# A change to a kernel

A Trainium2 kernel in raw Bass. Each change is traced through the code before it is run; then its result is given, and at the end why.

## The inputs

From the reference program:

~~~python
D_MODEL = 1024
BATCH = 1
SEQ = 512
DEPTH = 1
GRID_W = 64
CTX_LEN = 256
HG_HEADS = 4
HG_DK = 128
HG_DV = 128
HG_KEY = HG_HEADS * HG_DK
HG_VAL = HG_HEADS * HG_DV
HG_CHUNK = 64
ATT_HEADS = 8
ATT_KV_HEADS = 2
ATT_HEAD_DIM = 64
ATT_GROUPS = ATT_HEADS // ATT_KV_HEADS
ATT_Q = ATT_HEADS * ATT_HEAD_DIM
ATT_KV = ATT_KV_HEADS * ATT_HEAD_DIM
Q_BLOCK = 128
ROPE_AXIS_DIM = ATT_HEAD_DIM // 2
ROPE_THETA = 10000.0
N_EXPERTS = 16
EC_CAPACITY_FACTOR = 2
EXPERT_FF = 1024
IN_SPLITS = (HG_KEY, HG_KEY, HG_KEY, HG_VAL, HG_VAL, ATT_Q, ATT_KV, ATT_KV, D_MODEL, D_MODEL)
IN_COLS = 3 * HG_KEY + 2 * HG_VAL + ATT_Q + 2 * ATT_KV + 2 * D_MODEL
N_MOD = 6
NORM_EPS = 1e-6
HEAD_DIM = 64
N_ATTN_HEADS = 8
N_KV_GROUPS = 2
HEADS_PER_GROUP = N_ATTN_HEADS // N_KV_GROUPS
ATTN_WIDTH = N_ATTN_HEADS * HEAD_DIM
CONV_WIDTH = D_MODEL - ATTN_WIDTH
KV_WIDTH = N_KV_GROUPS * HEAD_DIM
N_BRANCH = 3
CMP_BLOCK = 32
CMP_STRIDE = 16
CMP_HIDDEN = 4 * HEAD_DIM
SEL_BLOCK = 64
WINDOW = 512
def setup_inputs(seed=0):
    out = dict(first_inputs(seed))
    for name, value in second_inputs(seed + 1).items():
        if name != "x":
            out[name + "_2"] = value
    return out
def setup_inputs(seed=0):
    import zlib
    import numpy as np
    out = dict(_drawn_inputs(seed))
    spreads = {}
    factors = {'ctx': 4.917,
     'b_mod': 3.23,
     'hg_norm_g': 3.653,
     'q_norm_g': 8.0,
     'k_norm_g': 8.0,
     'g_mix_norm_2': 3.026,
     'g_q_2': 8.0,
     'g_k_2': 8.0,
     'b_cmp1_2': 8.0,
     'b_cmp2_2': 30.916,
     'g_out_2': 4.507,
     'g_ffn_norm_2': 4.195}
    for name, (base, spread) in spreads.items():
        noise = np.random.default_rng([zlib.crc32(name.encode()), seed]).standard_normal(out[name].shape)
        drawn = base * np.exp(spread * noise) if base else spread * noise
        out[name] = __import__('jax').numpy.asarray(drawn.astype(out[name].dtype))
    for name, factor in factors.items():
        out[name] = (out[name] * factor).astype(out[name].dtype)
    return out
~~~

## The kernel

This version passes the check below. Parts that the changes do not touch are left out, as marked.

~~~python
import itertools
from contextlib import ExitStack
import numpy as np
import concourse.bass as bass
from concourse import mybir
F32 = mybir.dt.float32
F32R = mybir.dt.float32r
U8 = mybir.dt.uint8
U32 = mybir.dt.uint32
ALU = mybir.AluOpType
ACT = mybir.ActivationFunctionType
AX = mybir.AxisListType.X
# ... lines 13 to 22 left out
class Signal:
    def __init__(self, sem):
        self.sem, self.n, self.at, self.known, self.total = sem, 0, {}, False, 0
    def up(self, key=None):
        self.n += 1
        if key is not None:
            assert self.at.get(key, self.n) == self.n, key
            self.at[key] = self.n
        return 1
# ... lines 32 to 56 left out
class Ring:
    FIRST = (0, 6, 2, 0, 4, 3)
    ONCE = {7: "gathered", 15: "gathered", 19: "mixed"}
    def __init__(self, tensor, sems, units, more, once):
# ... lines 61 to 63 left out
        self.slots, self.value, self.before, self.free = [], [], [], {}
# ... lines 65 to 67 left out
        for i, (name, sources, k, width) in enumerate(units):
# ... lines 69 to 71 left out
            elif k == 2:
# ... lines 73 to 118 left out
def weight_units(d):
# ... lines 120 to 143 left out
    u += [(("conv", s), *cols(w2, 1304 + 512 * s, 512)) for s in range(3)]
# ... lines 145 to 162 left out
def program(nc, d, out):
# ... lines 164 to 166 left out
    CONST, KEEP, HT, DYN, END = 16384, 18720, 28448, 34592, 53144
# ... lines 168 to 252 left out
    wc2, cmk = m9.take("wc2", [128, 2, 2, 64]), m9.take("cmk", [128, 4, 32])
# ... lines 254 to 261 left out
    cp = Area(nc, KEEP + 2048, KEEP + 3072).take("cp", [128, 8, 4, 32])
# ... lines 263 to 303 left out
    def bank(key):
        b, n = where.get(key, (0, 2))
# ... lines 306 to 328 left out
    pe_sel, act_sel, dve_sel = signal("pe_sel"), signal("act_sel"), signal("dve_sel")
# ... lines 330 to 355 left out
    sec_chunks += col_chunks(("conv",), lambda u: ("conv", u), 12, 4)
# ... lines 357 to 364 left out
    def parts(wR, chunks, n):
        _, _, ks, cs, _ = chunks[n]
        a, b = ks.stop - ks.start, cs.stop - cs.start
# ... lines 368 to 376 left out
    def pe(T):
# ... lines 378 to 433 left out
        def qkv():
            four, bs = Banks(0, 4), []
            def chunk(n, tiles):
                w = parts(wS, first_chunks, n)
                for i in tiles:
# ... lines 439 to 446 left out
                    elif i == 3:
# ... lines 448 to 502 left out
        def attention(pool, last):
            T.wait_ge(*act_in["qT", 3])
            def scores(u):
# ... lines 506 to 527 left out
            yield from attention_order(scores, lambda n: None, turn_p, values)
# ... lines 529 to 609 left out
        def combine(pool, q):
# ... lines 611 to 637 left out
            for l in range(len(LEVELS)):
# ... lines 639 to 648 left out
                elif l < 6:
# ... lines 650 to 727 left out
        def mix():
# ... lines 729 to 735 left out
            for n, (key, *_) in list(enumerate(mix_chunks))[4:]:
# ... lines 737 to 745 left out
                elif key[0] == "wb":
# ... lines 747 to 856 left out
        def second():
# ... lines 858 to 876 left out
            def compress2():
                T.wait_ge(*act_sel["hdn"])
                T.wait_ge(s_k2, 64)
                for v in range(2):
                    b = pool.take(T, ("kc", v), dve_sel["kc", v])
# ... lines 882 to 885 left out
            def compress3():
# ... lines 887 to 892 left out
                T.wait_ge(*dve_sel["kcn"])
                turn(b[:, 0:32], kcm[0:32, 0, :], 32).then_inc(pe_sel.sem, pe_sel.up("kcT"))
            for n, (key, *_) in enumerate(sec_chunks):
# ... lines 896 to 910 left out
                elif key[0] == "conv":
                    chunk_tile(pool, key, wR2, sec_chunks, n, (lambda t, k: hR2[:, t, k, :]), range(8), dve_sec["conv", key[1]])
                    if 7 <= key[1] < 11:
                        (hidden, compress1, compress2, compress3)[key[1] - 7]()
                else:
                    name, kk = key
                    cs = sec_chunks[n][3]
# ... lines 918 to 921 left out
                    for i in range(4):
                        for k in range(2):
                            for j, (s, t) in enumerate(TERMS):
                                mm = T.matmul(bs[i][:, 0:cs.stop - cs.start], hR2[:, s, kk + k, 128 * i:128 * i + 128],
# ... lines 926 to 930 left out
        def select():
# ... lines 932 to 941 left out
            def scores(m):
# ... lines 943 to 955 left out
                mm.then_inc(pe_sel.sem, pe_sel.up(("s", m)))
            def conv_sum():
                b = pool.take(T, "vc2", act_sel["rinv"])
                T.wait_ge(*pool_sec["vc2"])
                T.matmul(b, ones, vsq[0], start=True, stop=True).then_inc(pe_sel.sem, pe_sel.up("vc2"))
            def c_scores():
                T.wait_ge(*act_sel["kcT"])
                b = pool.take(T, "cs", dve_sel["cs"], 2)
                for i in range(4):
                    for j in range(4):
                        for g in range(2):
                            gs, o = slice(64 * g, 64 * g + 64), 512 * g + 128 * j + 32 * i
                            mm = T.matmul(b[:, o:o + 32], q2T[gs, j, 128 * i:128 * i + 128], kcT[gs, :], start=True, stop=True)
                mm.then_inc(pe_sel.sem, pe_sel.up("cs"))
            def c_turn():
                b = pool.take(T, "cpT", dve_sel["cpT"], 2)
                T.wait_ge(*dve_sel["cp"])
                for h in range(8):
                    mm = turn(b[:, 128 * h:128 * h + 128], cp[:, h].rearrange("p i s -> p (i s)"))
                mm.then_inc(pe_sel.sem, pe_sel.up("cpT"))
            def turn2(m):
                i, js, v = sel_steps[m]
                T.wait_ge(*dve_sel["sc", m])
                for g in range(2):
                    b = pool.take(T, ("pT2", m, g), (dve_sel if v * g else act_sel)["pT", m, g])
                    for c in range(len(js) * (i + 1)):
                        mm = turn(b[:, 128 * c:128 * c + 128], p2[m % 4][:, g, 128 * c:128 * c + 128])
                    mm.then_inc(pe_sel.sem, pe_sel.up(("pT", m, g)))
            def values2(m):
                i = sel_steps[m][0]
                b = pool.take(T, ("o2", i), dve_sel["mx", i])
                T.wait_ge(*dve_sel["cpT"])
                rs = slice(32 * i, 32 * i + 32)
                for g in range(2):
                    gs = slice(64 * g, 64 * g + 64)
                    T.matmul(b[gs, :], kcm[rs, 1, gs], cpT[rs, 4 * g:4 * g + 4, :].rearrange("p j q -> p (j q)"),
                             start=True, stop=False)
                for v, vt in enumerate((ksw, kww)):
                    T.wait_ge(*act_sel["pT", m - 1 + v, 1 - v])
                    if v:
                        T.wait_ge(*dve_sel["pT", m, 1])
                    for c in range(i + 1):
                        for g in range(2):
                            mm = T.matmul(b[64 * g:64 * g + 64, :], vt[:, c, 128 + 64 * g:192 + 64 * g],
                                          pT2[v][:, c, g].rearrange("p j q -> p (j q)"), start=False,
                                          stop=(v == 1 and c == i))
                mm.then_inc(pe_sel.sem, pe_sel.up(("o", i)))
            def square2(i):
                b = pool.take(T, ("tot2", i), dve_sel["tot", i] if i else act_sel["rms2", 0])
                T.wait_ge(*act_sel["sqa", i])
# ... lines 1006 to 1012 stand in the diff
        def ffn():
            pool = Banks(0, 7)
            total = Banks(7, 8).take(T, "total3", dve_ffn["share"])
            down = {}
            for n, (key, *_) in enumerate(ffn_chunks):
                if key[0] == "wo2":
                    t = key[1]
                    chunk_tile(pool, key, wR3, ffn_chunks, n, (lambda t, k: hR3[:, t, (k + 4) % 8, :]), mix_tiles, dve_ffn["x4", t],
                               (lambda k: dve_ffn["mR", k]) if t == 0 else None)
                    if t == 4:
                        total3(total, 0)
                    if t == 7:
                        pool = Banks(0, 8)
                        for i in range(4):
                            for q in range(2):
                                if (i, q) == (1, 0):
                                    total3(total, 1)
                                if (i, q) == (2, 1):
                                    b = pool.take(T, "sum3", act_ffn["rinv"])
                                    T.wait_ge(*dve_ffn["share"])
                                    T.matmul(b, ones, tmp[:, 2, :], start=True, stop=True) \
                                        .then_inc(pe_ffn.sem, pe_ffn.up("sum3"))
                                b = pool.take(T, ("xo", i, q), act_ffn["xo", i, q])
                                for k in range(4):
                                    mm = turn(b[:, 128 * k:128 * k + 128], xT[:, 4 * q + k, 128 * i:128 * i + 128])
                                mm.then_inc(pe_ffn.sem, pe_ffn.up(("xo", i, q)))
                elif key[0] == "up":
                    r, j = key[1:]
                    chunk_tile(pool, key, wR3, ffn_chunks, n, (lambda t, k: xR3[:, t, k, :]), range(8), dve_ffn["u", r, j],
                               (lambda k: dve_ffn["h4", k]) if r + j == 0 else None)
                else:
                    r, k = key[1:]
                    if k == 0:
                        T.wait_ge(*dve_ffn["uR", r, 3])
                        down = []
                    T.wait_ge(*dve_lo[key])
                    o = parts(wR3, ffn_chunks, n)
                    for m in range(8):
                        i, q = m // 2, m % 2
                        if k == 0:
                            down.append(pool.take(T, ("down", r, m), dve_ffn["xo", r, m]))
                        for j, (s, t) in enumerate(TERMS):
                            mm = T.matmul(down[m], uR[:, r % 2, s, k, 128 * i:128 * i + 128],
                                          o[t][:, 0, 512 * q:512 * q + 512], start=(k + j == 0), stop=(k == 3 and j == 2))
                        if k == 3:
                            mm.then_inc(pe_mm.sem, pe_mm.up((key, m)))
                    if k < 3:
                        mm.then_inc(pe_mm.sem, pe_mm.up((key, 0)))
        setup()
        qkv()
# ... lines 1063 to 1075 left out
        turn_query(rest, 0)
        turn_query(rest, 1)
        next(zero)
        turn_query(rest, 2)
        turn_query(rest, 3)
        for _ in zero:
            pass
        both = attention(rest, levels)
        for q in range(3):
            weave([combine(levels, q), prepare(gates, q + 1), modulation(gates, *MODS[q])] +
                  ([head_norms()] if q == 2 else []), both, FILL[q])
        for _ in both:
            pass
        ahead = gate_tiles(rest)
        weave([combine(levels, 3), modulation(gates, *MODS[3])], ahead, (2,))
        for _ in ahead:
            pass
        W.free["scan"] = pe_scan["o", 3, 2]
        mix()
        W.free["xk"], W.free["uT"], W.free["mixed"] = pe_mix["xT", 7], dve_mix["uR", 7], pe_mix["sums", 1]
        W.free["gathered"] = s_ga, 16
        router()
        W.free["strips"] = pe_moe["aff"]
        experts()
        second()
        select()
        ffn()
    def attention_order(scores, scale, turn_p, values):
        for n in range(18):
            if n < 16:
                scores(2 * n)
            if n % 2 and n > 1:
                values(n - 2)
            yield
            if n < 16:
                scores(2 * n + 1)
            if 1 <= n < 17:
                turn_p(n - 1, 0)
            yield
            if 1 <= n < 17:
                turn_p(n - 1, 1)
            if n < 16:
                scale(n)
            yield
    def nothing(*args):
        return None
    def turned2(m, g):
        i, js, v = sel_steps[m]
        to, b = pT2[v][:, 0:i + 1, g, js[0]:js[-1] + 1, :], bank(("pT2", m, g))[:, 0:128 * len(js) * (i + 1)]
        if len(js) == 1:
            return to[:, :, 0, :], b.rearrange("p (c q) -> p c q", q=128)
# ... lines 1127 to 1133 stand in the diff
        for m in range(n_steps + 4):
            if m < n_steps:
                scores(m)
            if m == 2:
                conv_sum()
            if m - 3 in ends:
# ... lines 1140 to 1156 stand in the diff
            if m - 4 in ends:
                square2(sel_steps[m - 4][0])
    def load_rows(E, first, n, done):
        at = [0, 0]
        for i, (t, name, k) in enumerate(((0, "c", 8), (0, "c_ctx", 8), (0, "norm1_g", 8), (0, "norm2_g", 8),
                                          (0, "final_norm_g", 8), (0, "g_mix_norm_2", 8), (0, "g_out_2", 8),
                                          (0, "g_ffn_norm_2", 8), (0, "b_mod", 48), (0, "hg_norm_g", 4),
                                          (1, "hg_lb_logits", 16), (1, "conv_w_2", 12), (1, "b_cmp1_2", 4),
                                          (1, "pe_cmp_2", 32))):
            src = d[name].rearrange("(r p) -> r p", p=128)
            if first <= i < first + n and name == "g_out_2":
                E.dma_start(rows[at[t]:at[t] + 4, t, :].rearrange("j (g e) -> j g e", g=2),
                            d[name][0:512].rearrange("(g j e) -> j g e", g=2, e=64)).then_inc(done, 16)
                E.dma_start(rows[at[t] + 4:at[t] + 8, t, :], src[4:8]).then_inc(done, 16)
            elif first <= i < first + n:
                E.dma_start(rows[at[t]:at[t] + k, t, :], src).then_inc(done, 16)
            at[t] += k
    def act(A):
        def copy_hi(wR, chunks, n):
            key, unit, ks, cs, _ = chunks[n]
            A.wait_ge(*W.ready(unit))
            if n >= 2:
                A.wait_ge(*done(chunks, n - 2))
            A.copy(parts(wR, chunks, n)[0], W.view(unit)[:, ks, cs]).then_inc(act_hi.sem, act_hi.up(key))
        def inverse_root(to, src, scale, s, key, bias=None):
            A.activation(to, src, ACT.Ln, bias=eps if bias is None else bias, scale=scale).then_inc(s.sem, s.up())
            A.wait_ge(*s.last)
            A.activation(to, to, ACT.Exp, scale=-0.5).then_inc(s.sem, s.up(key))
        def setup():
            s = act_in
            A.wait_ge(*dve_in["rows0"])
            load_rows(A, 0, 8, s_rows)
            def squares(tiles, arrived):
                A.wait_ge(arrived, 16)
                for i in tiles:
                    if s.n:
                        A.wait_ge(*s.last)
                    A.activation(sqj, xt[:, i, :], ACT.Square, accum_out=ss[:, i:i + 1]).then_inc(s.sem, s.up(("ss", i)))
            def root(a, z):
                A.wait_ge(*dve_in["ms", a])
                A.activation(ss[:, a:z], ss[:, a:z], ACT.Sqrt).then_inc(s.sem, s.up(("rms", a)))
            def tokens(k):
                A.wait_ge(*pe_in["hx", k])
                A.activation(hT[:, k, 256:768], bank(("hx", k)), ACT.Identity, bias=modc[:, k, 0:1],
                             scale=A1[:, 0, k:k + 1]).then_inc(s.sem, s.up(("hx", k)))
                A.wait_ge(*dve_in["hx", k - 1])
                A.copy(hSt[:, k - 1, :], hT[:, k - 1, 256:768]).then_inc(s.sem, s.up(("hi", k - 1)))
                A.wait_ge(*act_in["hx", k])
                A.copy(hSt[:, k, :], hT[:, k, 256:768]).then_inc(s.sem, s.up(("hi", k)))
            squares(range(2, 4), s_x)
            A.wait_ge(*dve_in["colB"])
# ... lines 1208 to 1258 left out
        def attention():
            s = act_att
            def scores(u):
# ... lines 1262 to 1283 left out
            yield from attention_order(scores, scale, turn_p, values)
# ... lines 1285 to 1393 left out
        def mix():
# ... lines 1395 to 1411 left out
            def after(key):
                if key[0] == "mg":
                    branch_gate(*key[1:])
                elif key[0] == "wb":
# ... lines 1416 to 1529 left out
        def second():
# ... lines 1531 to 1534 left out
            def compress1():
                A.wait_ge(*pe_sel["hdn"])
                A.wait_ge(*dve_sec["qn", 1])
                for hh in range(2):
                    for v in range(2):
                        o = 128 * hh + 64 * v
                        b = bank("hdn")[:, o:o + 64].rearrange("p (g s) -> p g s", g=2)
                        c = A.activation(hdn[hh][:, v], b.unsqueeze(2).broadcast_to([128, 2, 4, 32]), ACT.Gelu_apprx_tanh,
# ... lines 1543 to 1545 left out
            def compress2():
                A.wait_ge(*dve_sel["ms"])
# ... lines 1548 to 1560 left out
            def after(key):
                name = {0: ("k", 0), 1: ("k", 1), 2: ("q", 0), 3: ("q", 1)}.get(key[1]) if key[0] == "conv" else None
# ... lines 1563 to 1566 left out
                if key[0] in ("kv", "q", "kw") and key[1] == 6:
                    if key[0] == "kv":
                        A.wait_ge(*dve_sec["cT"])
                    for i in range(4):
# ... lines 1571 to 1574 left out
                        elif key[0] == "q":
# ... lines 1576 to 1581 left out
                if key[0] == "conv" and key[1] >= 8:
                    (hidden, compress1, compress2, nothing)[key[1] - 8]()
                if key == ("conv", 10):
# ... lines 1585 to 1601 left out
        def select():
            s = act_sel
            for g in (pe_mm[("conv", 11), 0], act_sec.end, dve_sec.end, dve_lo[("conv", 11)]):
# ... lines 1605 to 1607 left out
                A.copy(q2T[:, :, 128 * i:128 * i + 128], bank(("q2T", i)).rearrange("p (j q) -> p j q", j=4)) \
                    .then_inc(s.sem, s.up(("q2T", i)))
            def scores(m):
                i, js, _ = sel_steps[m]
                nk = 128 * (i + 1)
                if m >= 4:
                    A.wait_ge(*pe_sel["pT", m - 4, 1])
                A.wait_ge(*dve_sel["max", m])
                for g in range(2):
                    for j in range(len(js)):
                        x = len(js) * g + j
                        c = A.activation(p2[m % 4][:, g, nk * j:nk * j + nk],
                                         bank(("s2", m))[:, 512 * g + nk * j:512 * g + nk * j + nk], ACT.Exp,
                                         bias=st2[:, m % 4, 0, x:x + 1], accum_out=st2[:, m % 4, 1, x:x + 1])
                c.then_inc(s.sem, s.up(("e", m)))
            def conv_sum():
                A.wait_ge(*pe_sel["vc2"])
                inverse_root(rinv, bank("vc2")[:, 0:512], 1.0 / 512, s, "rinv")
            def c_exp():
                A.wait_ge(*dve_sel["cd"])
                A.activation(cp[:, :, :, 0:31], cp[:, :, :, 0:31], ACT.Exp).then_inc(s.sem, s.up("ce"))
            def turn2(m):
                i, js, v = sel_steps[m]
                if i < 3 and js[0] + v == 0:
                    A.wait_ge(*pe_sel["o", i + 1])
                for g in range(2 - v):
                    A.wait_ge(*pe_sel["pT", m, g])
                    A.copy(*turned2(m, g)).then_inc(s.sem, s.up(("pT", m, g)))
            def values2(m):
                i = sel_steps[m][0]
                A.wait_ge(*pe_sel["o", i])
                if i < 2:
                    A.wait_ge(*pe_sel["tot", i + 2])
                A.activation(sq[:, i % 2, :], bank(("o2", i)), ACT.Square).then_inc(s.sem, s.up(("sqa", i)))
            def square2(i):
                if i == 0:
                    A.wait_ge(*pe_sel["tot", 0])
                    inverse_root(rinv[:, 0:128], bank(("tot2", 0))[:, 0:128], 1.0 / 512, s, ("rms2", 0))
            def drain(m):
                if m == 0:
                    A.wait_ge(*pe_sel["s", len(sel_steps) - 1])
                    A.wait_ge(*dve_sel["conv"])
                    conv_hi((4, 5))
                    A.wait_ge(*pe_sel["pT", len(sel_steps) - 3, 1])
                    copy_hi(wR3, ffn_chunks, 0)
                else:
                    conv_hi((6, 7))
                    A.wait_ge(*dve_sel["tot", 1])
                    A.activation(rinv[:, 128:512], rinv[:, 128:512], ACT.Ln).then_inc(s.sem, s.up())
                    A.wait_ge(*s.last)
                    A.activation(rinv[:, 128:512], rinv[:, 128:512], ACT.Exp, scale=-0.5).then_inc(s.sem, s.up("rinv1"))
# ... lines 1659 to 1665 stand in the diff
            for n in range(len(ffn_chunks) + 1):
                if 0 < n < len(ffn_chunks):
                    copy_hi(wR3, ffn_chunks, n)
                if n == 0:
                    A.wait_ge(*dve_sel["n2"])
                    for k in range(4):
                        A.copy(hR3[:, 0, k + 4], mixT[:, k, :]).then_inc(s.sem, s.up(("mR", k)))
                    continue
                key = ffn_chunks[n - 1][0]
                if key[0] == "wo2":
                    t = key[1]
                    A.wait_ge(*dve_ffn["x4", t])
                    if t >= 4:
                        A.wait_ge(*pe_ffn["sums", 0])
                    A.activation(squares3[t % 4], xT[:, t, :], ACT.Square).then_inc(s.sem, s.up(("sq", t)))
                    A.activation(xR3[:, 0, t], xT[:, t, :], ACT.Copy, scale=colA[:, 56 + t:57 + t]) \
                        .then_inc(s.sem, s.up(("h4", t)))
                    if t == 7:
                        A.wait_ge(*dve_ffn["mR", 7])
                        for i in range(4):
                            for q in range(2):
                                if (i, q) == (2, 0):
                                    A.wait_ge(*pe_ffn["sum3"])
                                    inverse_root(rinv, bank("sum3")[:, 0:512], 1.0 / (32 * 1024), s, "rinv")
                                A.wait_ge(*pe_ffn["xo", i, q])
                                A.copy(xo[:, i, q, :], bank(("xo", i, q))).then_inc(s.sem, s.up(("xo", i, q)))
                elif key[0] == "up":
                    r, j = key[1:]
                    A.wait_ge(*pool_ffn["u", r, j])
                    if r < 2:
                        A.wait_ge(*pe_mm[("wo2", 7), 0])
                    else:
                        A.wait_ge(*pe_mm[("down", r - 2, 3), 7])
                    A.copy(uR[:, r % 2, 0, j], tmp[:, j, :]).then_inc(s.sem, s.up(("uR", r, j)))
        setup()
        qkv()
        def head_norms():
            for h in range(2):
                yield
                A.wait_ge(*pe_scan["hn", h])
                A.activation(dg, bank(("hn", h))[:, 0:512], ACT.Ln, bias=eps, scale=1.0 / 128) \
                    .then_inc(act_scan.sem, act_scan.up(("lnh", h)))
                A.wait_ge(*act_scan.last)
                A.activation(dg, dg, ACT.Exp, scale=-0.5).then_inc(act_scan.sem, act_scan.up(("hn", h)))
                yield
                yield
                yield
                yield
        def tokens(ks):
            for k in ks:
                A.copy(hR1(0, k), hT[:, k, 256:768]).then_inc(act_mix.sem, act_mix.up(("hR", k)))
# ... lines 1717 to 1767 left out
    def dve(V):
        def sub_lo(wR, chunks, n):
            key, unit, ks, cs, last = chunks[n]
            hi, lo = parts(wR, chunks, n)
            V.wait_ge(*act_hi[key])
            V.tensor_tensor(lo, W.view(unit)[:, ks, cs], hi.bitcast(F32), ALU.subtract) \
# ... lines 1774 to 1783 left out
        def mod_cols(j):
# ... lines 1785 to 1788 left out
            V.tensor_reduce(o, bank(("modT", j))[:, 0:512].rearrange("p (j c x) -> p j x c", j=4, c=4)[:, :, 0:2, :], AX,
                            ALU.add).then_inc(s.sem, s.up(("col", j)))
            V.wait_ge(*s.last)
            V.tensor_tensor(o, o, bmod[:, j0:j0 + 4].unsqueeze(2).broadcast_to([128, 4, 2]), ALU.add) \
# ... lines 1793 to 1874 left out
        def head_norm(s, src, nt, nh, gain, scale, t, r, name, act, P=128, root=True, ahead=None):
# ... lines 1876 to 1879 left out
            V.tensor_reduce(r[0:P, 0:n], t[0:P, 0:64 * n].rearrange("p (n e) -> p n e", e=64), AX, ALU.add) \
# ... lines 1881 to 1890 left out
            r4 = r[0:P, 0:n].rearrange("p (t h) -> p t h", h=nh).unsqueeze(3).broadcast_to([P, nt, nh, 64])
# ... lines 1892 to 1895 left out
            g4 = gain.unsqueeze(1).unsqueeze(1).broadcast_to([P, nt, nh, 64])
            V.tensor_tensor(src, src, g4, ALU.mult).then_inc(s.sem, s.up())
        def rotate(src, nt, nh):
# ... lines 1899 to 1906 left out
            V.tensor_tensor(a4, a4, rope[:, :, 1, :].unsqueeze(2).broadcast_to([128, nt, nh, 64]), ALU.mult) \
                .then_inc(s.sem, s.up())
            V.tensor_tensor(src, src, rope[:, :, 0, :].unsqueeze(2).broadcast_to([128, nt, nh, 64]), ALU.mult) \
# ... lines 1910 to 1952 left out
        def attention():
            s = dve_att
            def scores(u):
                n, kh = divmod(u, 2)
                V.wait_ge(*pe_att["s", u])
                V.tensor_reduce(st[:, n % 2, 0, kh, :], bank(("s", u)).rearrange("p (g x) -> p g x", g=2)[:, :, 0:384], AX,
                                ALU.max, negate=True).then_inc(s.sem, s.up(("max", u)))
            def scale(n):
# ... lines 1961 to 1964 left out
                V.tensor_tensor(gap, low[:, 0:1, :].broadcast_to([128, 2, 2]), neg, ALU.subtract) \
# ... lines 1966 to 1973 left out
                V.tensor_tensor(r, gap, low[:, 1:2, :].broadcast_to([128, 2, 2]), ALU.mult).then_inc(s.sem, s.up())
# ... lines 1975 to 1980 left out
            yield from attention_order(scores, scale, lambda n, g: None, lambda n: None)
        def prepare(q):
# ... lines 1983 to 1985 left out
            T6 = dec.unsqueeze(3).broadcast_to([128, 2, 6, 128])
# ... lines 1987 to 2039 left out
        def combine(q):
# ... lines 2041 to 2044 left out
            def diagonal(c0):
                s4 = SS[:, c0:c0 + 2].rearrange("p c h t -> p (c h) t")
                b4 = bank(("diag", q, c0))[:, 0:512].rearrange("p (x t) -> p x t", x=4)
                id4 = ident.unsqueeze(1).broadcast_to([128, 4, 128])
# ... lines 2049 to 2080 left out
            def level(l):
# ... lines 2082 to 2086 left out
                V.copy_predicated(to, mk.unsqueeze(1).broadcast_to([128, 8, 64 // m, m]),
# ... lines 2088 to 2123 left out
        def mix():
# ... lines 2125 to 2146 left out
            def router_weights():
# ... lines 2148 to 2152 left out
                V.tensor_tensor(ws, wr[:, :, 0:16], shift.unsqueeze(2).broadcast_to([128, 8, 16]), ALU.mult) \
                    .then_inc(s.sem, s.up())
                V.wait_ge(*s.last)
                V.tensor_reduce(wsum, ws.rearrange("p k n -> p n k"), AX, ALU.add).then_inc(s.sem, s.up("wsum"))
                V.tensor_tensor(wr[:, :, 0:16], wr[:, :, 0:16], fold[:, 0:8].unsqueeze(2).broadcast_to([128, 8, 16]),
# ... lines 2158 to 2163 left out
            def after(key):
                if key[0] == "mg":
                    return
                elif key[0] == "wb":
# ... lines 2168 to 2193 left out
                elif key[0] == "wo":
# ... lines 2195 to 2221 left out
        def router():
# ... lines 2223 to 2230 left out
            V.tensor_reduce(lgt, bank("logitT")[:, 0:512].rearrange("p (i c x) -> p i x c", i=4, c=4)[:, :, 0:16, :], AX,
# ... lines 2232 to 2234 left out
            V.tensor_tensor(lgt, lgt, rinvc.unsqueeze(2).broadcast_to([128, 4, 16]), ALU.mult).then_inc(s.sem, s.up())
            V.wait_ge(*s.last)
            V.tensor_tensor(lgt, lgt, crow.unsqueeze(1).broadcast_to([128, 4, 16]), ALU.add).then_inc(s.sem, s.up())
            V.wait_ge(*s.last)
            V.tensor_reduce(lst[:, 0, :], lgt, AX, ALU.max).then_inc(s.sem, s.up())
            V.wait_ge(*s.last)
            V.tensor_tensor(lgt, lgt, lst[:, 0, :].unsqueeze(2).broadcast_to([128, 4, 16]), ALU.subtract) \
                .then_inc(s.sem, s.up("lg"))
            V.wait_ge(*act_moe["lg"])
            V.tensor_reduce(lst[:, 1, :], lgt, AX, ALU.add).then_inc(s.sem, s.up())
# ... lines 2245 to 2247 left out
            V.tensor_tensor(lgt2.rearrange("p u (h x) -> p h u x", h=2)[:, :, :, 0:16],
                            lgt.rearrange("p (h u) x -> p h u x", h=2),
                            lst[:, 2, :].rearrange("p (h u) -> p h u", h=2).unsqueeze(3).broadcast_to([128, 2, 2, 16]),
# ... lines 2251 to 2314 left out
        def second():
            s = dve_sec
            def compress2():
                for v in range(2):
                    V.wait_ge(*pe_sel["kc", v])
                    V.tensor_tensor(kcm[:, v, :].rearrange("p (g e) -> p g e", g=2),
                                    bank(("kc", v))[:, 0:128].rearrange("p (g e) -> p g e", g=2),
                                    gb[:, 6 + v, :].unsqueeze(1).broadcast_to([128, 2, 64]), ALU.add) \
                        .then_inc(dve_sel.sem, dve_sel.up(("kc", v)))
                V.wait_ge(*dve_sel.last)
                head_norm(dve_sel, kcm[0:32, 0, :].rearrange("p (t h e) -> p t h e", t=1, e=64), 1, 2, gb[0:32, 3, :], 1.0, tA2,
                          rr2, "ms", act_sel["rms"], 32, root=False)
                dve_sel.also("kcn")
# ... lines 2328 to 2330 left out
            def after(key):
# ... lines 2332 to 2339 left out
                elif key[0] == "conv":
# ... lines 2341 to 2355 left out
                    if c < 4:
                        V.tensor_tensor(uh[:, c, 2:514], b, cN, ALU.mult).then_inc(s.sem, s.up(("conv", c)))
                    elif c < 8:
                        u, v = uh[:, c - 4, :], vc[:, c - 4, :]
                        V.wait_ge(*s.last)
                        V.tensor_tensor(u[:, 2:514], u[:, 2:514], b, ALU.mult).then_inc(s.sem, s.up(("conv", c)))
# ... lines 2362 to 2372 left out
                    else:
                        V.wait_ge(*dve_sec["tap", c - 4, 2])
                        V.tensor_tensor(vc[:, c - 8, :], vc[:, c - 8, :], b, ALU.mult).then_inc(s.sem, s.up(("conv", c)))
# ... lines 2376 to 2392 left out
                    after(sec_chunks[0][0])
                if n > 1:
                    after(sec_chunks[n - 1][0])
                if 5 <= n < 13:
                    k = n - 5
                    V.wait_ge(*dve_moe["h3", k])
                    V.scalar_tensor_tensor(xT[:, k, :], xT[:, k, :], colA[:, 32 + k:33 + k], rinv, ALU.mult, ALU.mult) \
                        .then_inc(s.sem, s.up())
        def select():
            s = dve_sel
            for g in (pe_mm[("conv", 11), 0], act_hi[("conv", 11)], act_sec.end, dve_sec.end):
                V.wait_ge(*g)
            V.wait_ge(s_k2, 64)
            def scores(m):
                i, js, _ = sel_steps[m]
                nk, nj = 128 * (i + 1), len(js)
                b = bank(("s2", m))
                b = b.rearrange("p (g x) -> p g x", g=2)[:, :, 0:nk * nj].rearrange("p g (j k) -> p g j k", k=nk)
                V.wait_ge(*pe_sel["s", m])
                V.tensor_reduce(st2[:, m % 4, 0, 0:2 * nj].rearrange("p (g j) -> p g j", g=2), b, AX, ALU.max, negate=True) \
                    .then_inc(s.sem, s.up(("max", m)))
                if m:
                    scale(m - 1)
            def scale(m):
                i, js, v = sel_steps[m]
                nk, nj = 128 * (i + 1), len(js)
                r = st2[:, m % 4, 2, 0:2 * nj]
                gates = gat[:, i, :].rearrange("p (g j b) -> p g j b", g=2, b=3)[:, :, js[0]:js[-1] + 1, 1 + v]
                V.wait_ge(*act_sel["e", m])
                V.reciprocal(r, st2[:, m % 4, 1, 0:2 * nj]).then_inc(s.sem, s.up())
                V.wait_ge(*s.last)
                V.tensor_tensor(r.rearrange("p (g j) -> p g j", g=2), r.rearrange("p (g j) -> p g j", g=2), gates, ALU.mult) \
                    .then_inc(s.sem, s.up())
                V.wait_ge(*s.last)
                if nj == 1:
                    for g in range(2):
                        p = p2[m % 4][:, g, 0:nk]
                        V.tensor_scalar(p, p, r[:, g:g + 1], None, ALU.mult).then_inc(s.sem, s.up())
                else:
                    p = p2[m % 4][:, :, 0:nk * nj].rearrange("p g (j k) -> p g j k", k=nk)
                    r4 = r.rearrange("p (g j) -> p g j", g=2).unsqueeze(3).broadcast_to([128, 2, nj, nk])
                    V.tensor_tensor(p, p, r4, ALU.mult).then_inc(s.sem, s.up())
                s.also(("sc", m))
            def mix_conv(c):
                V.wait_ge(*act_sel["rinv"])
                V.scalar_tensor_tensor(mixT[:, 4 + c, :], vc[:, c, :], colA[:, 52 + c:53 + c], rinv, ALU.mult,
                                       ALU.mult).then_inc(s.sem, s.up())
                if c == 1:
                    s.also("conv")
            cp3, cst3 = cp.rearrange("p h i s -> p (h i) s"), cst.rearrange("p x h i -> p x (h i)")
            def c_scores():
# ... lines 2444 to 2470 stand in the diff
                V.wait_ge(*pe_sel["cpT"])
                V.tensor_copy(cpT, bank("cpT").rearrange("p (h q) -> p h q", h=8)).then_inc(s.sem, s.up("cpT"))
            def turn2(m):
                i, js, v = sel_steps[m]
                if m == len(sel_steps) - 2:
                    scale(m + 1)
                if v:
                    if i < 3 and js[0] == 0:
                        V.wait_ge(*pe_sel["o", i + 1])
                    V.wait_ge(*pe_sel["pT", m, 1])
                    V.tensor_copy(*turned2(m, 1)).then_inc(s.sem, s.up(("pT", m, 1)))
            def values2(m):
                i = sel_steps[m][0]
                if i == 0:
                    V.wait_ge(*act_sel["rinv1"])
                    V.tensor_tensor(mixT[:, 0:4, 128:512], mixT[:, 0:4, 128:512],
                                    rinv[:, 128:512].unsqueeze(1).broadcast_to([128, 4, 384]), ALU.mult).then_inc(s.sem, s.up())
                V.wait_ge(*act_sel["sqa", i])
                V.tensor_tensor(mixT[:, 0:4, 128 * i:128 * i + 128],
                                bank(("o2", i))[:, 0:512].rearrange("p (k q) -> p k q", k=4),
                                colA[:, 48:52].unsqueeze(2).broadcast_to([128, 4, 128]), ALU.mult) \
                    .then_inc(s.sem, s.up(("mx", i)))
# ... lines 2493 to 2498 stand in the diff
                    V.wait_ge(*act_sel["rms2", 0])
                    V.wait_ge(*dve_sel["mx", 0])
                    V.tensor_tensor(mixT[:, 0:4, 0:128], mixT[:, 0:4, 0:128],
                                    rinv[:, 0:128].unsqueeze(1).broadcast_to([128, 4, 128]), ALU.mult) \
                        .then_inc(s.sem, s.up("n2"))
            def drain(m):
                if m == 1:
                    sub_lo(wR3, ffn_chunks, 0)
                for k in (4, 5) if m == 0 else (6, 7):
# ... lines 2508 to 2514 stand in the diff
            for n in range(len(ffn_chunks) + 1):
                if 0 < n < len(ffn_chunks):
                    sub_lo(wR3, ffn_chunks, n)
                if n == 0:
                    for k in range(4):
                        V.wait_ge(*act_ffn["mR", k])
                        V.tensor_tensor(hR3[:, 1, k + 4], mixT[:, k, :], hR3[:, 0, k + 4].bitcast(F32), ALU.subtract) \
                            .then_inc(s.sem, s.up(("mR", k)))
                    continue
                key = ffn_chunks[n - 1][0]
                if key[0] == "wo2":
                    t = key[1]
                    V.wait_ge(*pe_mm[key, 0])
                    V.tensor_tensor(xT[:, t, :], xT[:, t, :], bank(key)[:, 0:512], ALU.add).then_inc(s.sem, s.up(("x4", t)))
                    V.wait_ge(*act_ffn["h4", t])
                    V.scalar_tensor_tensor(xR3[:, 1, t], xT[:, t, :], colA[:, 56 + t:57 + t], xR3[:, 0, t].bitcast(F32),
                                           ALU.mult, ALU.subtract).then_inc(s.sem, s.up(("h4", t)))
                    if t == 7:
                        V.wait_ge(*pe_ffn["sums", 1])
                        V.tensor_copy(tmp[:, 2, :], bank("total3")[:, 0:512]).then_inc(s.sem, s.up("share"))
                        V.wait_ge(*act_ffn["rinv"])
                elif key[0] == "up":
                    r, j = key[1:]
                    m = tmp[:, j, :]
                    V.wait_ge(*pe_mm[key, 0])
                    if r:
                        V.wait_ge(*dve_ffn["uR", r - 1, j])
                    V.scalar_tensor_tensor(m, bank(key)[:, 0:512], 0.0, rinv, ALU.max, ALU.mult) \
                        .then_inc(s.sem, s.up(("u", r, j)))
                    V.wait_ge(*act_ffn["uR", r, j])
                    V.tensor_tensor(uR[:, r % 2, 1, j], m, uR[:, r % 2, 0, j].bitcast(F32), ALU.subtract) \
                        .then_inc(s.sem, s.up(("uR", r, j)))
                elif key[2] == 3:
                    r = key[1]
                    for b in range(8):
                        i, q = b // 2, b % 2
                        V.wait_ge(*pe_mm[key, b])
                        if r:
                            V.wait_ge(*dve_ffn["xo", r - 1, b])
                        elif b == 0:
                            V.wait_ge(*act_ffn["xo", 3, 1])
                        V.tensor_tensor(xo[:, i, q, :], xo[:, i, q, :], bank(("down", r, b))[:, 0:512], ALU.add) \
                            .then_inc(s.sem, s.up(("xo", r, b)))
        setup()
        keys_and_queries()
        def head_norms():
            s = dve_scan
            V.wait_ge(*dve_scan["o", 1, 2])
            for h in range(2):
                V.wait_ge(*s.last)
                V.tensor_tensor(dg, oT[:, h, :], oT[:, h, :], ALU.mult).then_inc(s.sem, s.up(("hsq", h)))
# ... lines 2566 to 2622 left out
    def pool(G):
        def scan():
            s = pool_scan
            G.wait_ge(*pe_in["qT", 3])
            for q in range(4):
                r, GG = q % 2, GGs[q % 2]
                for l, m in enumerate(LEVELS):
# ... lines 2630 to 2633 left out
                    ref = ref.broadcast_to([128, 2, 256 // m, m])
# ... lines 2635 to 2638 left out
                    elif q:
# ... lines 2640 to 2677 left out
        G.dma_start(cmk, d["k_cm"]).then_inc(s_k2, 16)
        G.wait_ge(s_sh, 128)
        for v in range(2):
            for g in range(2):
                source = shA[:, 2 * v + g, :].rearrange("p (i l) -> p i l", l=16)
                for half in range(2):
                    src = source[:, half:half + 31, :].rearrange("p i (l u) -> p l u i", u=2)[:, :, 0, :]
                    pe_ = colB[:, 32 + 16 * v + 8 * half:40 + 16 * v + 8 * half]
                    G.tensor_tensor(blkT[:, 8 * half:8 * half + 8, v, g, 0:31], src,
                                    pe_.unsqueeze(2).broadcast_to([128, 8, 31]), ALU.add).then_inc(pool_sec.sem, pool_sec.up())
# ... lines 2688 to 2707 left out
    def sync(S):
        S.dma_start(ident, d["k_ident"]).then_inc(s_ident, 16)
        S.dma_start(xt[:, 2:6, :], d["x"].rearrange("(t p) n -> p t n", p=128)).then_inc(s_x, 16)
        for i in W.order():
# ... lines 2712 to 2716 left out
            for held in W.before[i]:
                S.wait_ge(*W.free.get(held, (s_rows, 0)))
# ... lines 2719 to 2740 left out
def constants():
# ... lines 2742 to 2754 left out
    cs = np.concatenate([co, co], -1).reshape(512, 64)
    sn = np.concatenate([-si, si], -1).reshape(512, 64)
    c["k_rope"] = np.ascontiguousarray(np.stack([cs, sn], 1).reshape(4, 128, 2, 64).transpose(1, 0, 2, 3)).astype(np.float32)
# ... lines 2758 to 2793 left out
~~~

## The check

Each version is built for the chip and then run in the instruction-level simulator with its race detector on. The run must end, and the outputs must be finite and agree with the reference within bounds. A version can fail by a data race, a semaphore race, a deadlock, NaN or inf, wrong values, a read of memory that it has not written, or a refusal by the build. The simulator fills memory that was never written with NaN and refuses most reads of bytes that still belong to an earlier tile.

## Change 1, to the kernel above

~~~diff
--- before.py
+++ after.py
@@ -1006,7 +1006,7 @@
                 for j in range(4):
                     mm = T.matmul(b[:, 0:128], ones, sq[:, i % 2, 128 * j:128 * j + 128], start=(j == 0), stop=(j == 3))
                 mm.then_inc(pe_sel.sem, pe_sel.up(("tot", i)))
-            select_order(scores, conv_sum, nothing, c_scores, nothing, nothing, c_turn,
+            select_order(scores, conv_sum, nothing, c_scores, nothing, nothing, nothing, c_turn,
                          nothing, lambda m: None, turn2, values2, square2)
         def total3(total, n):
             shares([total], [lambda k: ones[:, 0:32]], squares3, n, {4 * n + 3: act_ffn["sq", 4 * n + 3]}, (pe_ffn, ("sums", n)))
@@ -1127,7 +1127,7 @@
         if i == 0:
             return to[:, 0], b.rearrange("p (j q) -> p j q", q=128)
         return to.rearrange("p c j q -> p j c q"), b.rearrange("p (j c q) -> p j c q", c=i + 1, q=128)
-    def select_order(scores, conv_sum, mix_conv, c_scores, c_exp, c_norm, c_turn, c_put, drain, turn2, values2,
+    def select_order(scores, conv_sum, mix_conv, c_scores, c_max, c_exp, c_norm, c_turn, c_put, drain, turn2, values2,
                      square2):
         n_steps = len(sel_steps)
         ends = list(last_of.values())
@@ -1140,17 +1140,19 @@
                 values2(m - 3)
             if 2 <= m < n_steps + 2:
                 turn2(m - 2)
+            if m == 1:
+                c_scores()
+            if m == 2:
+                c_max()
             if m == 3:
-                c_scores()
-            if m == 4:
                 c_exp()
-            if m in (5, 6):
-                c_norm(m - 5)
-            if m == 7:
+            if m in (4, 5, 6, 7):
+                c_norm(m - 4)
+            if m == 8:
                 c_turn()
-            if m == 8:
+            if m == 9:
                 c_put()
-            for k in {7: (2,), 9: (3, 0), 10: (1,)}.get(m, ()):
+            for k in {10: (2, 3), 11: (0, 1)}.get(m, ()):
                 mix_conv(k)
             if m in (n_steps, n_steps + 1):
                 drain(m - n_steps)
@@ -1659,7 +1661,7 @@
             def conv_hi(ks):
                 for k in ks:
                     A.copy(hR3[:, 0, k - 4], mixT[:, k, :]).then_inc(act_ffn.sem, act_ffn.up(("mR", k)))
-            select_order(scores, conv_sum, nothing, nothing, c_exp, nothing, nothing,
+            select_order(scores, conv_sum, nothing, nothing, nothing, c_exp, nothing, nothing,
                          nothing, drain, turn2, values2, square2)
         def ffn():
             s = act_ffn
@@ -2444,27 +2446,31 @@
                 V.wait_ge(*pe_sel["cs"])
                 V.tensor_tensor(cp.rearrange("p h i s -> p (h i s)"), bank("cs"), cb.rearrange("p h i s -> p (h i s)"), ALU.add) \
                     .then_inc(s.sem, s.up("cs"))
+            def c_max():
+                V.wait_ge(*dve_sel["cs"])
+                V.tensor_reduce(cst3[:, 0], cp3[:, :, 0:31], AX, ALU.max).then_inc(s.sem, s.up("cm"))
             def c_exp():
-                V.wait_ge(*dve_sel["cs"])
-                V.tensor_reduce(cst3[:, 0], cp3[:, :, 0:31], AX, ALU.max).then_inc(s.sem, s.up())
-                V.wait_ge(*s.last)
+                V.wait_ge(*dve_sel["cm"])
                 V.tensor_tensor(cp3, cp3, cst3[:, 0].unsqueeze(2).broadcast_to([128, 32, 32]), ALU.subtract) \
                     .then_inc(s.sem, s.up("cd"))
             def c_norm(n):
                 if n == 0:
                     V.wait_ge(*act_sel["ce"])
-                    V.tensor_tensor(cp, cp, cmk.unsqueeze(1).broadcast_to([128, 8, 4, 32]), ALU.mult).then_inc(s.sem, s.up())
-                    V.wait_ge(*s.last)
+                    V.tensor_tensor(cp, cp, cmk.unsqueeze(1).broadcast_to([128, 8, 4, 32]), ALU.mult) \
+                        .then_inc(s.sem, s.up("masked"))
+                elif n == 1:
+                    V.wait_ge(*dve_sel["masked"])
                     V.tensor_reduce(cst3[:, 1], cp3[:, :, 0:31], AX, ALU.add).then_inc(s.sem, s.up("sum"))
-                else:
+                elif n == 2:
                     V.wait_ge(*dve_sel["sum"])
                     V.tensor_scalar(cst3[:, 1], cst3[:, 1], 1e-30, None, ALU.max).then_inc(s.sem, s.up())
                     V.wait_ge(*s.last)
                     V.reciprocal(cst3[:, 1], cst3[:, 1]).then_inc(s.sem, s.up())
                     V.wait_ge(*s.last)
                     V.tensor_tensor(cst[:, 2], cst[:, 1], gat.rearrange("p i (h b) -> p h i b", b=3)[:, :, :, 0], ALU.mult) \
-                        .then_inc(s.sem, s.up())
-                    V.wait_ge(*s.last)
+                        .then_inc(s.sem, s.up("inverse"))
+                else:
+                    V.wait_ge(*dve_sel["inverse"])
                     V.tensor_tensor(cp3, cp3, cst3[:, 2].unsqueeze(2).broadcast_to([128, 32, 32]), ALU.mult) \
                         .then_inc(s.sem, s.up("cp"))
             def c_put():
@@ -2493,6 +2499,8 @@
             def square2(i):
                 if i:
                     V.wait_ge(*pe_sel["tot", i])
+                    if i == 3:
+                        V.wait_ge(*dve_sel["conv"])
                     V.tensor_scalar(rinv[:, 128 * i:128 * i + 128], bank(("tot2", i))[:, 0:128], 1.0 / 512, EPS, ALU.mult,
                                     ALU.add).then_inc(s.sem, s.up(("tot", i)))
                 else:
@@ -2508,7 +2516,7 @@
                     V.wait_ge(*act_ffn["mR", k])
                     V.tensor_tensor(hR3[:, 1, k - 4], mixT[:, k, :], hR3[:, 0, k - 4].bitcast(F32), ALU.subtract) \
                         .then_inc(dve_ffn.sem, dve_ffn.up(("mR", k)))
-            select_order(scores, nothing, mix_conv, c_scores, c_exp, c_norm, nothing,
+            select_order(scores, nothing, mix_conv, c_scores, c_max, c_exp, c_norm, nothing,
                          c_put, drain, turn2, values2, square2)
         def ffn():
             s = dve_ffn
~~~

### Trace

1. Hunks in order.
 - PE call of `select_order`: one more `nothing`.
 - Signature: `c_max` inserted after `c_scores`.
 - Schedule: `c_scores` m=3→1, new `c_max` at 2, `c_exp` 4→3, `c_norm` 5,6→4..7 (index 0..3), `c_turn` 7→8, `c_put` 8→9, `mix_conv` to `{10: (2, 3), 11: (0, 1)}`. It touches PSUM keys "cs" and "cpT", and in SBUF, among others, q2T, cp, cst, cpT, mixT, vc, rinv.
 - ACT call: one more `nothing`.
 - DVE bodies: `c_max` split out of `c_exp`, `c_norm` split in four, new keys "cm", "masked", "inverse" on dve_sel.
 - DVE `square2`: a wait on "conv" for i == 3.
 - DVE call: passes `c_max`.

2. Argument positions. The signature has 13 names: scores, conv_sum, mix_conv, c_scores, c_max, c_exp, c_norm, c_turn, c_put, drain, turn2, values2, square2. PE passes scores, conv_sum, nothing, c_scores, nothing ×3, c_turn, nothing, lambda, turn2, values2, square2: 13, with c_turn eighth. ACT passes scores, conv_sum, nothing ×3, c_exp, nothing ×3, drain and the last three: 13, with c_exp sixth. DVE passes scores, nothing, mix_conv, c_scores, c_max, c_exp, c_norm, nothing, c_put, drain and the last three: 13. All land on their names.

3. Trip count. The definition of `sel_steps` is left out. `turned2` separates one-head steps, steps with i == 0 and the general case, and `sc` tiles use 512 columns per group. That fits 8 steps for i=3, 8 for i=2, 4 for i=1, 4 for i=0, so ends 7, 15, 19, 23 and 24 steps. `values2` with i=3 then runs at m=10 and `square2(3)` at m=11. This is an inference from widths, not a printed line.

4. DVE chain on cp. m=1: add into cp, raises "cs". m=2: `V.wait_ge(*dve_sel["cs"])`, reduce into cst[:,0], raises "cm". m=3: `V.wait_ge(*dve_sel["cm"])`, subtract, raises "cd". ACT at m=3 waits "cd" and raises "ce". m=4: wait "ce", multiply by cmk, raises "masked". m=5: wait "masked", reduce, raises "sum". m=6: wait "sum", then max, reciprocal and gate product, with `s.last` between, raises "inverse". m=7: wait "inverse", product into cp, raises "cp". The Trainium skill, on the Vector engine, says its drain does not make a same-engine read-after-write safe. Each such pair here has a semaphore wait, so the splits lose none. Each key is raised once, which satisfies the assertion in `up`.

5. Operands. The split moves existing instructions unchanged; `c_max` reads cp3[:, :, 0:31] in SBUF and writes 32 values. Nothing new goes to PSUM, and the shapes match those used before.

6. Does the chain deadlock? PE at m=1 issues scores(1), then c_scores. DVE at m=1 runs scores(1), scale(0), which waits "e",0, then waits "cs". ACT at m=0 and 1 runs only scores, waiting "max". No loop. At m=2 PE issues scores(2), conv_sum, turn2(0); ACT does scores(2), waits vc2, then turn2(0); DVE does scores(2), scale(1), turn2(0), c_max. At m=3 ACT reaches c_exp after turn2(1), and DVE reaches its c_exp after turn2(1); the latter needs only PE's pT 1. At m=4 DVE waits "ce", which ACT issues at m=3. No circular edge appears.

7. Tail of the chain. PE at m=8 waits "cp", which DVE raises at m=7. DVE at m=9 waits "cpT", which PE raises at m=8. PE's `values2` at m=10 waits dve "cpT". Every wait looks backward, so this closes.

8. PSUM rotation. PE now takes cs before s2 and vc2. Is a bank's release behind the take that needs it? The body of `Banks` and this pool's span are left out. With an eight-bank rotation, the takes after cs are s2 (2), vc2, pT0 (2), s3 (2): reuse of the cs banks needs dve "cs", from DVE's m=1, which needs nothing later of PE. After cpT at m=8 come s9 (2) and pT7 (2), then s10. DVE at m=9 must pass turn2(7), which waits PE's pT 7,1, before it frees cpT. With six or more banks pT7 does not sit on cpT's banks, so no cycle arises. A four-bank pool shared with scores would cycle; the printed two-bank takes for cs and cpT, and `Banks(0, 8)` elsewhere, make that unlikely, though the line is not shown.

9. Does c_scores at m=1 read q2T before it is written? It reads all four 128-column blocks. Its own wait is `T.wait_ge(*act_sel["kcT"])`, whose raising line is left out. In the old place, turn2(0) had waited dve "sc",0, hence act "e",0, hence every q2T copy, since those precede scores on ACT's counter. At m=1 that chain is gone. What remains is the guard inside PE's `scores`, left out, plus pool guards. Scores(0) has i=3 by step 3 and must wait for the q2T block of index 3. If ACT copies 0..3 ascending, that wait covers all four; the three hidden lines on ACT fit a plain loop with a wait. The printed `T.wait_ge(*act_in["qT", 3])` in attention is the same idiom. Under a descending copy order that wait alone would not cover all blocks. The printed lines do not fully close this, and show no fault.

10. Another lost edge: conv_sum's `T.wait_ge(*pool_sec["vc2"])` came before c_scores on PE and now comes after. Does cp's memory (KEEP + 2048 to KEEP + 3072) hold something that GpSimd still reads for vc2? The printed operand of that sum is `vsq[0]`, whose placement is left out, as is GpSimd's source. DVE entered select after `dve_sec.end`, `act_sec.end` and conv 11 on PE, so only GpSimd readers could be open. No printed line puts such a buffer there.

11. Inputs of the earlier add and multiply: cb and cmk. `V.wait_ge(s_k2, 64)` precedes everything in DVE's select, and the cmk DMA raises s_k2. The load of cb is not printed; the same entry wait stands before both old and new places with no printed cb wait between.

12. mix_conv. The order stays 2, 3, 0, 1, and c == 1 is last, so `s.also("conv")` still covers all four. Writes to mixT[:, 4..7] only move later. If cp shares room with mixT chunks 4 and 5, DVE has by m=9 waited pe "cpT", so PE's reads of cp are done. ACT's `conv_hi((4, 5))` at m=24 waits "conv", and (6, 7) follows it. Consumers are ordered.

13. rinv. mix_conv(0) and (1) at m=11 read all 512 columns; `square2(3)` right after writes rinv[:, 384:512]. The new `if i == 3: V.wait_ge(*dve_sel["conv"])` orders exactly that write-after-read. Later pieces i=2, 1 come at m=19 and 23, and ACT's square2(0) at m=27. DVE issues `mix_conv(1)`, which raises "conv", before `square2(3)`, so the wait cannot cycle.

14. Weighing. No fault follows from the printed lines. The riskiest new access is c_scores reading q2T at m=1; it is closed if scores(0)'s q2T wait and the pool guards cover all copies. Next is cp's first write before vc2. The write to rinv, the obvious hazard, is closed by the added "conv" wait. The forecast is a pass, with a data race as the main alternative.

Verdict before the run: it passes the check (chance of passing: 70 in 100).

### Result

The version passed the check.

## Why change 1 passed

A near version failed with a data race:

~~~text
RaceCondition: Single-core race (core 0)
WRITE(rinv_126) without proper synchronization with prior op READ(rinv_126) which is DVE instruction #951, but this WRITE is only synchronized with DVE instructions through #946.
[cut]
~~~

From that version to this one:

~~~diff
--- before.py
+++ after.py
@@ -2500,4 +2500,6 @@
                 if i:
                     V.wait_ge(*pe_sel["tot", i])
+                    if i == 3:
+                        V.wait_ge(*dve_sel["conv"])
                     V.tensor_scalar(rinv[:, 128 * i:128 * i + 128], bank(("tot2", i))[:, 0:128], 1.0 / 512, EPS, ALU.mult,
                                     ALU.add).then_inc(s.sem, s.up(("tot", i)))
~~~

The weakest place was `rinv`. At m=11 the vector engine's `mix_conv(0)` and `mix_conv(1)` read all of `rinv`, and in the same trip `square2(3)` rewrites `rinv[:, 384:512]` (trip numbers from the inferred `sel_steps`). Its first wait, `V.wait_ge(*pe_sel["tot", i])`, follows work for that block on PE and says nothing of vector reads issued just before. The added `V.wait_ge(*dve_sel["conv"])` waits on the last `mix_conv`, c == 1, whose count includes the other three.

The near version differs only by that wait, and the message names the effect: a write to `rinv_126`, an earlier vector read (#951), and synchronization only through #946. The read is likely one of the two `mix_conv` at m=11. The deciding rule comes from the message: the checker demands a wait or an explicit drain for a write after a read on the vector engine too. The Trainium skill states the missing order for read-after-write.

The earlier kernel had the same write without this wait. There `mix_conv(1)` ran at m=10, and at m=11 `scale(10)` waits `V.wait_ge(*s.last)` on a later count of the same semaphore. The new schedule moves the reads past it.

On a chip. No chip run of this version is shown, and a pass in the simulator leaves that open.

The trace in hindsight. Step 13 decided it: it found the read of 512 columns, the rewrite of 384:512, and the wait between. Its trips 11, 19, 23 and 27 follow from step 3's 24 steps, inferred since `sel_steps` is not printed. Step 14 put `c_scores` reading `q2T` above `rinv`; the run reported no race there, while the near version raced on `rinv`. Steps 8, 9 and 10 rested on left-out lines: the pool span, the `q2T` guard, the placement of `vsq`. The pass settles these in the simulator, as it does step 11's load of `cb`.

To carry over. When a schedule change moves reads of a buffer later, check whether a same-engine write to it still has a wait counting past the last moved read; a wait on another engine's result need not cover it.
